# A change to a kernel

A Trainium2 kernel in raw Bass. Each change is traced through the code before it is run; then its result is given, and at the end why.

## The inputs

From the reference program:

~~~python
D_MODEL = 1024
BATCH = 1
SEQ = 1024
DEPTH = 1
D_FF = 2816
GLA_HEADS = 4
GLA_DK = D_MODEL // 2
GLA_DV = D_MODEL
GLA_HK = GLA_DK // GLA_HEADS
GLA_HV = GLA_DV // GLA_HEADS
GLA_GATE_RANK = 16
GLA_GATE_NORMALIZER = 16.0
GLA_CHUNK = 64
CONV_DIM = D_MODEL
CONV_WIDTH = 31
SPLIT_SIZES = (GLA_DK, GLA_DK, GLA_DV, GLA_GATE_RANK, GLA_DV, 2 * CONV_DIM, 2 * D_MODEL)
SPLIT_POINTS = tuple(int(s) for s in np.cumsum(SPLIT_SIZES)[:-1])
MIX_IN_WIDTH = int(sum(SPLIT_SIZES))
EPS = 1e-6
kernel_name = "hybrid_gla_conformer_conv_macaron"
_drawn_inputs = setup_inputs
def setup_inputs(seed: int = 0) -> dict:
    key = jax.random.key(seed)
    ks = jax.random.split(key, 24)
    f32 = jnp.float32
    L = DEPTH
    def nrm(k, shape, scale):
        return jax.random.normal(k, shape, f32) * scale
    def gain(k, shape):
        return 1.0 + 0.05 * jax.random.normal(k, shape, f32)
    return {
        "x": jax.random.normal(ks[0], (BATCH, SEQ, D_MODEL), f32),
        "ffn1_pre_g": gain(ks[1], (L, D_MODEL)),
        "ffn1_w_in": nrm(ks[2], (L, D_MODEL, 2 * D_FF), D_MODEL ** -0.5),
        "ffn1_w_out": nrm(ks[3], (L, D_FF, D_MODEL), D_FF ** -0.5),
        "ffn1_post_g": gain(ks[4], (L, D_MODEL)),
        "mix_pre_g": gain(ks[5], (L, D_MODEL)),
        "w_mix_in": nrm(ks[6], (L, D_MODEL, MIX_IN_WIDTH), D_MODEL ** -0.5),
        "gla_w_gate_up": nrm(ks[7], (L, GLA_GATE_RANK, GLA_DK), GLA_GATE_RANK ** -0.5),
        "gla_b_gate": nrm(ks[8], (L, GLA_DK), 0.1),
        "gla_norm_g": gain(ks[9], (L, GLA_HV)),
        "gla_w_proj": nrm(ks[10], (L, GLA_DV, D_MODEL), GLA_DV ** -0.5),
        "conv_dw_w": nrm(ks[11], (L, CONV_WIDTH, CONV_DIM), CONV_WIDTH ** -0.5),
        "conv_dw_b": nrm(ks[12], (L, CONV_DIM), 0.02),
        "conv_ln_g": gain(ks[13], (L, CONV_DIM)),
        "conv_ln_b": nrm(ks[14], (L, CONV_DIM), 0.02),
        "conv_w_proj": nrm(ks[15], (L, CONV_DIM, D_MODEL), CONV_DIM ** -0.5),
        "w_mix_out": nrm(ks[16], (L, D_MODEL, D_MODEL), D_MODEL ** -0.5),
        "mix_post_g": gain(ks[17], (L, D_MODEL)),
        "ffn2_pre_g": gain(ks[18], (L, D_MODEL)),
        "ffn2_w_in": nrm(ks[19], (L, D_MODEL, 2 * D_FF), D_MODEL ** -0.5),
        "ffn2_w_out": nrm(ks[20], (L, D_FF, D_MODEL), D_FF ** -0.5),
        "ffn2_post_g": gain(ks[21], (L, D_MODEL)),
    }
def setup_inputs(seed=0):
    import zlib
    import numpy as np
    out = dict(_drawn_inputs(seed))
    spreads = {}
    factors = {'conv_dw_b': 2.878, 'conv_ln_b': 5.617, 'ffn2_post_g': 3.473}
    for name, (base, spread) in spreads.items():
        noise = np.random.default_rng([zlib.crc32(name.encode()), seed]).standard_normal(out[name].shape)
        drawn = base * np.exp(spread * noise) if base else spread * noise
        out[name] = __import__('jax').numpy.asarray(drawn.astype(out[name].dtype))
    for name, factor in factors.items():
        out[name] = (out[name] * factor).astype(out[name].dtype)
    return out
~~~

## The kernel

This version passes the check below. Parts that the changes do not touch are left out, as marked.

~~~python
import concourse.bass as bass
from concourse import mybir
from contextlib import ExitStack
D, SEQ, DFF = 1024, 1024, 2816
HEADS, DK, DV, RANK = 4, 128, 256, 16
TAPS = 31
EPS = 1e-6
P = 128
KT = D // P
TT = SEQ // P
HALF = SEQ // 2
FB = DFF // P
# ... lines 13 to 116 left out
def build(nc, x, ffn1_w_in, ffn1_w_out, ffn1_post_g, w_mix_in, gla_w_gate_up, gla_w_proj, conv_w_proj,
# ... lines 118 to 139 left out
    with ctx:
# ... lines 141 to 182 left out
        T2 = at("T2_out", 22, [P, NM, HALF])
        B12 = at("B12_out", 64, [P, NM, HALF])
        f_raw = at("f_raw", 144, [P, RAWS, 2, HALF])
        f_h = [at(f"f_h{r}", kb, [P, 2, HALF], FR) for r, kb in enumerate((160, 168, 176, 104))]
        f_l = [at(f"f_l{r}", kb, [P, 2, HALF], FR) for r, kb in enumerate((164, 172, 180, 108))]
        glrT = at("glrT", 112, [2 * RANK, SEQ])
        b_sb = at("b_sb", 116, [P, SEQ])
        q_sb = at("q_sb", 120, [P, SEQ])
        k_sb = at("k_sb", 124, [P, SEQ])
        R = at("R", 128, [P, 3, SEQ])
        ON = at("ON", 128, [P, TT, DV])
        qb = at("qb", 140, [P, SEQ])
        kdT = at("kdT", 144, [P, SEQ])
        v_sb = at("v_sb", 148, [P, TT, DV])
        og = at("og", 156, [P, 2, SEQ])
        S_sb = at("S_sb", 164, [P, TT, DV])
        A_sb = at("A_sb", 172, [P, TT, P])
        ub = at("ub", 176, [P, 2, SEQ + TAPS - 1])
        c_out = at("c_out", 184.25, [P, SEQ])
        ot_out = at("ot_out", 188.25, [P, SEQ])
        tmp = at("tmp", 192.25, [P, 2, 2, 512])
        wgu = at("wgu", 200.5, [2 * RANK, P])
        junk_o = at("junk_o", 202.5, [P, DV])
        CB = at("CB", 144, [P, KT, SEQ])
        OTF = [[at(f"OTF{half}{k}", kb, [P, HALF]) for k, kb in enumerate(kbs)] for half, kbs in enumerate((
            (112, 114, 116, 118, 120, 122), (124, 126, 136, 138, 176, 178)))]
        sq = at("sq", 176, [P, 2, SEQ])
        gt = at("gt", 184, [P, 2, 2, 512])
        mt = at("mt", 192.25, [P, 2, 2, 512])
        vr = at("vr", 200.25, [P, 2, 512])
        ident = at("ident", 204.25, [P, P])
        masks = at("masks", 204.75, [P, 8, P], U8)
        cw = at("cw", 205.75, [P, 8 * TAPS])
        cols = at("cols", 206.75, [P, 64])
        el = at("el", 207, [P, TT])
        st = at("st", 207.0625, [P, 32])
        half_c = at("half_c", 207.1875, [P, 8])
        one_c = at("one_c", 207.25, [P, 1])
        ones_m = at("ones_m", 207.3125, [P, P])
        PU = nc.alloc_psum_tensor("PU", [P, 2, 2, 512], F32)
        PG = nc.alloc_psum_tensor("PG", [P, 2, 1024], F32)
        GL, CACC = PG[:, 0, :], PG[:, 1, :]
        BANK = {"X": [PU[:, p, 0, :] for p in range(2)], "Y": [PU[:, p, 1, :] for p in range(2)],
                "Z": [PG[:, p, 0:512] for p in range(2)], "W": [PG[:, p, 512:1024] for p in range(2)]}
        TB = {f: [BANK["Z"][0], BANK["W"][0], BANK["X"][0], BANK["Y"][0]] if f in ("T3", "T4") else
              [BANK["Z"][0], BANK["W"][0], BANK["W"][1], BANK["Y"][1]] for f in FILLS}
        OUTB = [[PG[:, 0, 0:512], PG[:, 0, 512:1024]], [PG[:, 1, 0:512], PG[:, 1, 512:1024]],
                [PU[:, 0, 0, :], PU[:, 0, 1, :]], [PU[:, 1, 0, :], PU[:, 1, 1, :]]]
        XB = [PU[:, 0, 0, :], PU[:, 0, 1, :], PU[:, 1, 1, :], PU[:, 1, 0, :]]
        YB = [PG[:, 0, 0:512], PG[:, 0, 512:1024], PG[:, 1, 0:512], PG[:, 1, 512:1024]]
        MIXB = [OUTB[0], OUTB[1], OUTB[3], OUTB[2]]
        def form_source(name, par):
            if name in ("S1", "S2", "S4"):
                return s_sum[:, ("S1", "S2", "S4").index(name), :, :]
            return {"A11": pw[:, par, 0, 0:4, :], "A12": pw[:, par, 0, 4:8, :],
                    "S3": pw[:, par, 1, 0:4, :], "A21": pw[:, par, 1, 0:4, :], "A22": pw[:, par, 1, 4:8, :]}[name]
# ... lines 239 to 244 stand in the diff
        w_hi, w_lo = sem("w_hi"), sem("w_lo")
        o_full = [sem("o_full0"), sem("o_full1")]
        o_hi, o_lo = sem("o_hi"), sem("o_lo")
        unit_done = sem("unit_done")
        unit_free = [sem("unit_free0"), sem("unit_free1")]
        g_done = sem("g_done")
        g_free = [sem("g_free0"), sem("g_free1")]
        h_hi, h_lo = sem("h_hi"), sem("h_lo")
        gate_full = [sem("gate_full0"), sem("gate_full1")]
        up_full = [sem("up_full0"), sem("up_full1")]
        form_sum, form_hi, form_lo, p_done = sem("form_sum"), sem("form_hi"), sem("form_lo"), sem("p_done")
        p1_taken, taken, gated0, gated1 = sem("p1_taken"), sem("taken"), sem("gated0"), sem("gated1")
        hid_ready, s_part = sem("hid_ready"), sem("s_part")
        e_stored, o_stored, s_stored = sem("e_stored"), sem("o_stored"), sem("s_stored")
        tr_done, x_hi, x_lo, t12_sum, t34_sum = [sem(n) for n in ("tr_done", "x_hi", "x_lo", "t12_sum", "t34_sum")]
        f_full = [sem(f"f_full{r}") for r in range(RAWS)]
        b12_full = [sem(f"b12_full{part}") for part in range(3)]
        t_sum, f_hi, f_lo, step_done, o_done, o_drained = [sem(n) for n in (
            "t_sum", "f_hi", "f_lo", "step_done", "o_done", "o_drained")]
        ident_in, mask_in, const_set, cols_in, taps_in = [sem(n) for n in (
            "ident_in", "mask_in", "const_set", "cols_in", "taps_in")]
        xt_in = [[sem(f"xt_in{half}{i}") for i in range(len(c))] for half, c in enumerate(XT_PARTS)]
        w0_in, w0_ready, xsq, xsq_sum, x_var, x_eps, x_rstd, x_diag, x_rows, row_copied = [sem(n) for n in (
            "w0_in", "w0_ready", "xsq", "xsq_sum", "x_var", "x_eps", "x_rstd", "x_diag", "x_rows", "row_copied")]
        g_scaled, g_half, x_norm, x_t = sem("g_scaled"), sem("g_half"), sem("x_norm"), sem("x_t")
        x_full = [sem(f"x_full{b}") for b in range(3)]
        sq_half, half_eps, pre_half = sem("sq_half"), sem("half_eps"), sem("pre_half")
        gb_full, sq1, rs1, post_a, x_new = [sem(n) for n in ("gb_full", "sq1", "rs1", "post_a", "x_new")]
        pre_mul, gain_in = sem("pre_mul"), sem("gain_in")
        x_stored = [sem(f"x_stored{t}") for t in range(TT)]
        sq2, rs2, xn_ready, xt_hi, pow_in = [sem(n) for n in ("sq2", "rs2", "xn_ready", "xt_hi", "pow_in")]
        wgu_full, lg_act, la_done, b_done, d_ready, e_ready, t_ready = [sem(n) for n in (
            "wgu_full", "lg_act", "la_done", "b_done", "d_ready", "e_ready", "t_ready")]
        qb_exp, qb_ready, el_ready, state_step, gla_zero = [sem(n) for n in (
            "qb_exp", "qb_ready", "el_ready", "state_step", "gla_zero")]
        o_sq, o_rs, pool_mul, conv_step, conv_free, ot_stored = [sem(n) for n in (
            "o_sq", "o_rs", "pool_mul", "conv_step", "conv_free", "ot_stored")]
        gate_stored = [sem("gate_stored0"), sem("gate_stored1")]
        c_stored = [sem("c_stored0"), sem("c_stored1")]
        ot_full = [sem("ot_full0"), sem("ot_full1")]
# ... lines 285 to 290 stand in the diff
        y_done, y_drained = sem("y_done"), sem("y_drained")
        out_stored = sem("out_stored")
        block = ctx.enter_context(nc.Block())
        @block.sync
        def _(sp):
            def raw(s, par, parts):
                if isinstance(s, int) and s < 2:
                    sp.wait_ge(t_sum, 3 * NM)
                else:
                    sp.wait_ge(w_lo, s - 1)
                for dst, src in parts:
                    sp.dma_start(dst, src).then_inc(raw_full[par], 16)
            def two_blocks(s, par, va, ca, vb, cb):
                raw(s, par, [(w_raw[:, par, :, 0:P], va[:, :, ds(ca, P)]),
                             (w_raw[:, par, :, P:2 * P], vb[:, :, ds(cb, P)])])
            def one_block(s, par, va, ca):
                raw(s, par, [(w_raw[:, par, 0:4, 0:P], va[:, 0:4, ds(ca, P)]),
                             (w_raw[:, par, 4:8, 0:P], va[:, 4:8, ds(ca, P)])])
            def wide(s, par, va, ca):
                raw(s, par, [(w_raw[:, par, 0:4, :], va[:, 0:4, ds(ca, 2 * P)]),
                             (w_raw[:, par, 4:8, :], va[:, 4:8, ds(ca, 2 * P)])])
            def oraw(n):
                if n >= 2:
                    sp.wait_ge(o_lo, n - 1)
                sp.dma_start(o_raw[:, n % 2, :], omv[:, OUT_KS[n], :]).then_inc(o_full[n % 2], 16)
            def residual(q, src, t):
                buf = xt_c[q][:, :] if t % 3 == 2 else xt[:, t % 3, :]
                sp.dma_start(buf, src[:, t, :]).then_inc(x_full[t % 3], 16)
            def store_x(q, dst, done, t):
                sp.wait_ge(x_new, 8 * q + t + 1)
                sp.dma_start(dst[:, t, :], FACC[:, t * D:(t + 1) * D]).then_inc(done[t], 16)
            def post_gain(q, g):
                sp.dma_start(gB[q][:, :], g[0, :].partition_broadcast(P)).then_inc(gb_full, 16)
            def pre_gain(g):
                sp.dma_start(gP[:, :], g[0, :].partition_broadcast(P)).then_inc(gain_in, 16)
            def load_xt(half, part):
                a, b = XT_PARTS[half][part]
                sp.dma_start(XT[:, xt_piece(half, a), a % 4:a % 4 + b - a, :],
                             xt_c_in[half, a:b, :, :].rearrange("k p t -> p k t")).then_inc(xt_in[half][part], 16)
            def gate_raw(par, wv, j):
                sp.dma_start(pw[:, par, 0, :, :], wv[:, :, ds(j * P, P)]).then_inc(gate_full[par], 16)
            def up_raw(par, wv, j):
                sp.dma_start(pw[:, par, 1, :, :], wv[:, :, ds(DFF + j * P, P)]).then_inc(up_full[par], 16)
            def pair_raw(n, j, par, wv):
                if n == 0 and isinstance(j, int) and j == 2:
                    sp.wait_ge(gate_full[0], 16)
                    sp.wait_ge(up_full[0], 16)
                else:
                    sp.wait_ge(form_lo, forms_done(n, j - 2, "A22"))
                gate_raw(par, wv, j)
                up_raw(par, wv, j)
            def store_even(n, m, src):
                sp.wait_ge(hid_ready, N_H * n + 4 * m + 2)
                sp.dma_start(f_d[ds(m, 1), :, F_A11, :].rearrange("a p t -> p (a t)"), src).then_inc(e_stored, 16)
            def store_odd_front():
                sp.wait_ge(hid_ready, 4)
# ... lines 347 to 444 left out
                s = S_HEAD + 8 * h
                par = [(S_HEAD + j) % 2 for j in range(8)]
                if first:
                    two_blocks(s + J_QK, par[J_QK], wmv, C_Q + h * DK, wmv, C_K + h * DK)
                    sp.wait_ge(g_done, G_N1B + 4)
                else:
                    one_block(s + J_OG0, par[J_OG0], wmv, C_OG + h * DV)
                    one_block(s + J_OG1, par[J_OG1], wmv, C_OG + h * DV + P)
                    sp.wait_ge(g_done, G_HEAD + 16 * h - 15)
                for part in range(2):
                    sp.dma_start(wgu[part * RANK:(part + 1) * RANK, :], gla_w_gate_up[0, :, ds(h * DK, DK)])\
                        .then_inc(wgu_full, 16)
                if not first:
                    store_c(h - 1, 0)
                    two_blocks(s + J_QK, par[J_QK], wmv, C_Q + h * DK, wmv, C_K + h * DK)
                wide(s + J_V, par[J_V], wmv, C_V + h * DV)
                if not first:
                    for d in range(2):
                        store_ot(h - 1, d)
                two_blocks(s + J_CA, par[J_CA], wmv, C_UA + 2 * h * P, wmv, C_UB + 2 * h * P)
                two_blocks(s + J_CB, par[J_CB], wmv, C_UA + (2 * h + 1) * P, wmv, C_UB + (2 * h + 1) * P)
                if not first:
                    store_c(h - 1, 1)
                for a, j in ((0, J_G0), (1, J_G1)):
                    two_blocks(s + j, par[j], wmv, C_GA + (2 * h + a) * P, wmv, C_GB + (2 * h + a) * P)
            def store_ot(h, d):
                sp.wait_ge(g_free[d], G_HEAD // 2 + 8 * h + 8)
                sp.dma_start(ot_d[ds(2 * h + d, 1), :, :].rearrange("a p t -> p (a t)"), ot_out[:, :])\
                    .then_inc(ot_stored, 16)
            def store_c(h, a):
                sp.wait_ge(conv_free, 2 + 2 * h + a + 1)
                sp.dma_start(c_d[ds(2 * h + a, 1), :, :].rearrange("a p t -> p (a t)"), c_out[:, :])\
                    .then_inc(c_stored[a], 16)
            head(0, True)
            with sp.Fori(1, HEADS) as h:
                head(h, False)
            wide(S_GP, S_GP % 2, wgv, 0)
            wide(S_GP + 1, (S_GP + 1) % 2, wgv, 2 * P)
            sp.wait_ge(ot_stored, 32 * (HEADS - 1))
            sp.wait_ge(g_done, G_HEAD + 16 * (HEADS - 1) + H_DIAG + 1)
            store_c(HEADS - 1, 0)
            for half in range(2):
                for k in range(OT_EARLY):
                    sp.dma_start(OTF[half][k][:, :], ot_d[k, :, half * HALF:(half + 1) * HALF]).then_inc(ot_full[half], 16)
            sp.wait_ge(g_done, G_HEAD + 16 * (HEADS - 1) + H_O + 2)
            for a in range(2):
                sp.wait_ge(c_stored[a], 16 * (HEADS - 1))
            for k in range(KT - 2):
                sp.dma_start(CB[:, CPLACE[k], :], c_d[k, :, :]).then_inc(c_early, 16)
            wide(S_GP + 2, S_GP % 2, wgv, 4 * P)
            sp.wait_ge(c_stored[0], 16 * HEADS)
            sp.wait_ge(ot_lo, 2 * KT)
            sp.dma_start(CB[:, CPLACE[KT - 2], :], c_d[KT - 2, :, :]).then_inc(c_late, 16)
            wide(S_GP + 3, (S_GP + 1) % 2, wgv, 6 * P)
            sp.wait_ge(conv_free, 2 + 2 * HEADS)
            for a in range(2):
# ... lines 501 to 513 stand in the diff
                    wide(S_CP, S_CP % 2, wcv, 0)
            wide(S_CP + 1, (S_CP + 1) % 2, wcv, 2 * P)
            for i in range(4):
                for half in range(2):
                    n = 2 * i + half
                    if n < 2:
                        sp.wait_ge(m_stored[half], 64)
                    else:
                        sp.wait_ge(mm_t, n - 1)
                    gates(n, 1)
                    sp.dma_start(mt[:, half, :, :],
                                 m_d[2 * i:2 * i + 2, :, half * HALF:(half + 1) * HALF].rearrange("a p t -> p a t"))\
                        .then_inc(mt_full[half], 16)
                s = S_CP + i + 1
                if i == 0:
                    sp.wait_ge(sq_sum, KT - 1)
                    oraw(0)
                    oraw(1)
                elif i < 3:
                    wide(s, s % 2, wcv, (i + 1) * 2 * P)
            oraw(2)
            sp.wait_ge(mm_t, 7)
            residual(1, x1_d, 0)
            sp.wait_ge(mm_t, 8)
            oraw(3)
            post_gain(1, mix_post_g)
            oraw(4)
            residual(1, x1_d, 1)
            oraw(5)
            residual(1, x1_d, 2)
            oraw(6)
            pre_gain(ffn2_pre_g)
            oraw(7)
            gate_raw(0, w2v, 0)
            up_raw(0, w2v, 0)
            gate_raw(1, w2v, 1)
            up_raw(1, w2v, 1)
            for t in range(TT):
                store_x(1, x2_d, x_stored, t)
                if t + 3 < TT:
                    residual(1, x1_d, t + 3)
            hidden_phase(1, w2v, o2v)
            for t in range(TT):
                sp.wait_ge(x_stored[t], 32)
            out_phase(1, o2v, 2, ffn2_post_g, x2_d, outv, [out_stored] * TT)
            sp.wait_ge(out_stored, 16 * TT)
        @block.tensor
        def _(pe):
            def dense(dst, hi, lo, xh, xl, ks=range(KT), ready=None, halfway=None):
                for n, k in enumerate(ks):
                    if halfway and n == KT // 2:
                        halfway()
                    if ready and n in ready:
                        pe.wait_ge(*ready[n])
                    pe.matmul(dst, hi(k), xh(k), start=(n == 0), stop=False)
                    pe.matmul(dst, hi(k), xl(k), start=False, stop=False)
                    last = pe.matmul(dst, lo(k), xh(k), start=False, stop=(n == KT - 1))
                return last
            def unit(u, p, s, par, half, nblk, ready=None, ks=range(KT), halfway=None):
                pe.wait_ge(w_lo, s + 1)
                if not (isinstance(u, int) and u == 0):
                    pe.wait_ge(unit_free[p], u)
                tok = slice(half * HALF, (half + 1) * HALF)
                for b in range(nblk):
                    col = slice(b * P, (b + 1) * P)
                    last = dense(PU[:, p, b, :], lambda k: w_h[:, par, k, col], lambda k: w_l[:, par, k, col],
                                 lambda k: XH[:, k, tok], lambda k: XL[:, k, tok], ks, None if b else ready, halfway and halfway[b])
                last.then_inc(unit_done, 1)
            def rank_unit(u, half, ready):
                par, tok, cols = S_HEAD % 2, slice(half * HALF, (half + 1) * HALF), slice(0, 2 * RANK)
                pe.wait_ge(w_lo, S_HEAD + 1)
                if u:
                    pe.wait_ge(unit_free[0], u)
                for k in range(KT):
                    if k in ready:
                        pe.wait_ge(*ready[k])
                    pe.matmul(PU[0:2 * RANK, 0, 0, :], w_h[:, par, k, cols], XH[:, k, tok], start=(k == 0), stop=False)
                    pe.matmul(PU[0:2 * RANK, 0, 0, :], w_h[:, par, k, cols], XL[:, k, tok], start=False, stop=(k == KT - 1))
                col = slice(P, 2 * P)
                dense(PU[:, 0, 1, :], lambda k: w_h[:, par, k, col], lambda k: w_l[:, par, k, col],
                      lambda k: XH[:, k, tok], lambda k: XL[:, k, tok]).then_inc(unit_done, 1)
            def v_unit(u, idx, s, par, half):
                pe.wait_ge(w_lo, s + 1)
                pe.wait_ge(unit_free[idx % 2], u)
                for j in range(4):
                    tok = slice((4 * half + j) * P, (4 * half + j + 1) * P)
                    last = dense(PU[:, idx % 2, j // 2, (j % 2) * DV:(j % 2 + 1) * DV],
# ... lines 601 to 615 left out
            def mix_out():
                for p in range(2):
                    g_wait(p, G_CP // 2)
                for n, k in enumerate(OUT_KS):
# ... lines 620 to 623 left out
                    if k < KT - 2:
                        for t in (0, 1, 3, 2) if k == 0 else range(4):
                            if k == 0 and t >= 2:
                                pe.wait_ge(unit_free[3 - t], U_END // 2)
# ... lines 628 to 649 left out
            def u_transposes(u, p0, half, fps=range(4)):
                transposes(lambda p, b: PU[:, p, b, :], unit_free, unit_done, u, p0, half, fps)
# ... lines 652 to 655 left out
            def product(n, name, j, par, slot=None, fills=None):
# ... lines 657 to 664 left out
                elif name == "P1" and not front:
                    pe.wait_ge(taken, taken_by(n, j - 1, "U2"))
                elif name == "P2":
                    pe.wait_ge(p1_taken, C_BASE[n] + j - 1 + n)
                elif name == "P7":
                    pe.wait_ge(taken, taken_by(n, j, "U2"))
                elif name == "P4":
# ... lines 672 to 699 left out
            def x_transposes(n, form):
# ... lines 701 to 708 left out
                for k in range(4):
# ... lines 710 to 712 left out
                    elif form == "T3" and k == 3:
                        pe.wait_ge(hid_ready, N_H * n + 2)
                    elif form != "B11":
# ... lines 716 to 720 left out
            def raw_block(up, half, bank, spread=None):
                dst = BANK[bank][0]
                for k in range(KT):
# ... lines 724 to 728 left out
                    elif k == 0:
# ... lines 730 to 806 left out
            def out_phase(n):
# ... lines 808 to 812 left out
                def bank_free(q, t):
                    if q == 0:
                        pe.wait_ge(taken, T_BASE[n + 1] - (7, 7, 3, 0)[t])
                    elif q == 1:
# ... lines 817 to 850 left out
            def head(h, first):
# ... lines 852 to 889 left out
                def states(half):
                    if half == 0:
                        for p in range(2):
                            pe.wait_ge(unit_free[p], u0 + J_V + 1)
# ... lines 894 to 908 left out
                if first:
# ... lines 910 to 918 left out
                    pe.wait_ge(unit_free[0], U_HEAD // 2 + 2)
# ... lines 920 to 965 left out
            def gp_part(half, b, ks, order=None):
# ... lines 967 to 969 left out
                for n, k in enumerate(ks):
                    if order is not None:
                        pe.wait_ge(ot_lo, order + n + 1)
                    dst = PU[:, half, b, :]
# ... lines 974 to 979 left out
            pe.wait_ge(unit_free[0], U_GP // 2)
            gp_part(0, 0, early, 0)
            gp_part(0, 1, early)
            pe.wait_ge(unit_free[1], U_GP // 2)
# ... lines 984 to 1026 left out
        def _(act):
# ... lines 1028 to 1035 left out
            def ohi(n):
# ... lines 1037 to 1040 left out
                elif k == 5:
                    act.wait_ge(w_lo, S_CP + 4)
                elif k == 6:
                    act.wait_ge(mm_t, 8)
                elif k == 7:
# ... lines 1046 to 1091 left out
            def u_fill(u, gain, half, fps=range(4)):
                fill(lambda p, b: PU[:, p, b, :], unit_done, u, gain, half, fps)
            def g_fill(g, gain, half):
                fill(lambda p, b: PG[:, p, b * 512:(b + 1) * 512], g_done, g, gain, half)
            def form(n, name, j, par, slot=None, freed=None):
# ... lines 1097 to 1100 left out
                elif name in ("A21", "A22"):
# ... lines 1102 to 1131 left out
            def hidden_pair(n, j, par, ahead, extra=None, copy=True):
                def following(name):
# ... lines 1134 to 1136 left out
                    elif extra and name in extra:
# ... lines 1138 to 1155 left out
            def xt_fill(form):
# ... lines 1157 to 1159 left out
                for k in range(4):
                    if form[0] == "B":
                        act.wait_ge(x_norm, fills_of(0, form) + k + 1)
                    elif k == 0:
# ... lines 1164 to 1236 left out
            def step_hi(n, l):
# ... lines 1238 to 1244 left out
                elif l < SETS:
# ... lines 1246 to 1257 left out
            def out_phase(n, q):
                for l in range(2, N_L):
# ... lines 1260 to 1262 left out
                    if n == 0:
                        if l in (64, 66, 68, 70):
                            square2(l // 2 - 32, 8, junk[0])
                        elif l == 65:
                            hi(0, 32, None)
                        elif l == 72:
# ... lines 1269 to 1302 left out
            def to_gate(h, k, half):
# ... lines 1304 to 1309 left out
                A(tmp[:, half, :, :], PU[:, half, :, :], ACT.Sigmoid).then_inc(unit_free[half], 1)
                act.wait_ge(unit_free[half], U_HEAD // 2 + 8 * h + j + 1)
                act.dma_start(gate_d[:, ds(2 * h + k, 1), :, half * HALF:(half + 1) * HALF]
                              .rearrange("a f p t -> p (a f) t"), tmp[:, half, :, :]).then_inc(gate_stored[half], 16)
            def head(h, first, final):
# ... lines 1315 to 1322 left out
                def to_tmp(j, half, turn, gated):
# ... lines 1324 to 1328 left out
                    A(tmp[:, half, 0, :], PU[:, half, gated, :], ACT.Sigmoid)
                    A(tmp[:, half, 1, :], PU[:, half, 0, :], ACT.Copy).then_inc(unit_free[half], 1)
# ... lines 1331 to 1334 left out
                if first:
                    def og_tmp(half, d, muls):
# ... lines 1337 to 1339 left out
                        bank = PU[:, d, 1 - d, :]
                        A(tmp[:, d, 0, :], bank, ACT.Sigmoid)
                        op = A(tmp[:, d, 1, :], bank, ACT.Copy)
                        if d == 0:
                            op = A(glrT[:, half * HALF:(half + 1) * HALF], PU[0:2 * RANK, 0, 0, :], ACT.Copy)
                        op.then_inc(unit_free[d], 1)
# ... lines 1346 to 1369 left out
                for half in range(2):
                    tok = slice(half * HALF, (half + 1) * HALF)
                    act.wait_ge(unit_done, u0 + 2 * J_QK + half + 1)
                    A(q_sb[:, tok], PU[:, half, 0, :], ACT.Copy, scale=DK ** -0.5)
                    A(k_sb[:, tok], PU[:, half, 1, :], ACT.Copy).then_inc(unit_free[half], 1)
# ... lines 1375 to 1378 left out
                def values(half):
                    act.wait_ge(unit_done, u0 + 2 * J_V + half + 1)
                    A(v_sb[:, 4 * half:4 * half + 4, :], PU[:, half, :, :].rearrange("p a (b n) -> p (a b) n", b=2),
                      ACT.Copy).then_inc(unit_free[half], 1)
# ... lines 1383 to 1436 left out
            def store_m(e, half):
                if e == 0:
                    act.wait_ge(m_ready, half + 1)
                else:
                    act.wait_ge(unit_free[half], U_GP // 2 + e + 1)
                act.dma_start(m_d[2 * e:2 * e + 2, :, half * HALF:(half + 1) * HALF].rearrange("a p t -> p a t"),
                              (gt if e else mt)[:, half, :, :]).then_inc(m_stored[half], 16)
            for half in range(2):
                act.wait_ge(unit_done, U_GP + half + 1)
                act.wait_ge(gate_stored[half], 32 * HEADS)
                A(mt[:, half, :, :], PU[:, half, :, :], ACT.Copy).then_inc(unit_free[half], 1)
# ... lines 1448 to 1452 left out
            for k in range(KT):
# ... lines 1454 to 1463 left out
                A(sq[:, k % 2, :], CB[:, CPLACE[k], :], ACT.Square).then_inc(sq_ready, 1)
# ... lines 1465 to 1482 left out
            for i in range(4):
# ... lines 1484 to 1488 left out
                elif i == 3:
# ... lines 1490 to 1513 left out
        def _(dve):
            TT_, STT, TS = dve.tensor_tensor, dve.scalar_tensor_tensor, dve.tensor_scalar
            posts = [0]
            def post(t, q):
# ... lines 1518 to 1523 left out
                if t in POOL_TILES:
                    dve.wait_ge(pre_mul, multiplied(q, t))
                    STT(f, f, r, res, ALU.mult, ALU.add).then_inc(x_new, 1)
# ... lines 1527 to 1529 left out
                STT(f, f, r, gB[q][:, :], ALU.mult, ALU.mult).then_inc(post_a, 1)
                dve.wait_ge(post_a, posts[0])
                TT_(f, f, res, ALU.add).then_inc(x_new, 1)
            def gain_half(t, q, c):
# ... lines 1534 to 1539 left out
                TT_(FACC[:, f:f + HALF], FACC[:, f:f + HALF], gB[q][:, c * HALF:(c + 1) * HALF], ALU.mult)\
                    .then_inc(pre_half, 1)
            def post_halves(t, q):
# ... lines 1543 to 1547 left out
                STT(f, f, st[:, 4 + t % 4:5 + t % 4], res, ALU.mult, ALU.add).then_inc(x_new, 1)
            def fill(banks, free, gain, half, hi0, fps=range(4)):
                for fp in fps:
                    for fi in range(2):
                        f = 2 * fp + fi
                        dve.wait_ge(xt_hi, hi0 + 8 * half + f + 1)
                        last = STT(XL[:, f, half * HALF:(half + 1) * HALF], banks(fp % 2, fi),
                                   cols[:, gain + f:gain + f + 1], XH[:, f, half * HALF:(half + 1) * HALF],
                                   ALU.mult, ALU.subtract)
                    last.then_inc(free[fp % 2], 1)
            def u_fill(gain, half, hi0, fps=range(4)):
                fill(lambda p, b: PU[:, p, b, :], unit_free, gain, half, hi0, fps)
# ... lines 1560 to 1566 left out
            def pre(t):
# ... lines 1568 to 1571 left out
                STT(f, f, st[:, 20 + t % 4:21 + t % 4], gP[:, :], ALU.mult, ALU.mult).then_inc(xn_ready, 1)
# ... lines 1573 to 1588 left out
            def sums(n, j, par, pairs):
# ... lines 1590 to 1596 left out
                elif n:
# ... lines 1598 to 1621 left out
            def hidden1(n, j, par):
# ... lines 1623 to 1626 left out
                elif n or not isinstance(j, int) or j > 1:
                    dve.wait_ge(o_stored, 16 * NM * n + 16 * pair_of(j) + O_EXTRA)
                TT_(hid[:, par, 1, :], u2[:, par, :], u4[:, par, :], ALU.mult).then_inc(hid_ready, 1)
            def hidden0(n, j, par):
                dve.wait_ge(gated0, FB * n + j + 1)
                dve.wait_ge(taken, taken_by(n, j, "C21"))
                TT_(hid[:, par, 0, :], u3[:, par, :], sb1[:, par, :], ALU.mult).then_inc(hid_ready, 1)
            def whole_hidden(n, half):
# ... lines 1635 to 1637 left out
                TT_(buf, BANK["Y"][0], buf, ALU.mult).then_inc(hid_ready, 1)
# ... lines 1639 to 1695 left out
            def step_sum(n, l):
# ... lines 1697 to 1705 left out
                elif name == "P6":
                    dve.wait_ge(t_sum, N_TSUM * n + m + 1)
                    op = TT_(T2[:, m, :], b, T1[:, m, :], ALU.subtract)
                elif name == "P7":
# ... lines 1710 to 1727 left out
            def drain(n, name, t):
# ... lines 1729 to 1735 left out
                elif name == "P6":
                    dve.wait_ge(o_drained, base + t + 1)
                    op = TT_(c21, bank, c11, ALU.add)
                elif name == "P5":
                    dve.wait_ge(o_drained, base + DRAINED["P6"] + t + 1)
                    op = TT_(c12, bank, c21, ALU.add)
                elif name == "P7":
# ... lines 1743 to 1745 left out
                elif name == "P4":
                    dve.wait_ge(o_drained, base + DRAINED["P7"] + 2 * t + 2)
                    op = TT_(c21, bank, c21, ALU.add)
                elif name == "P3":
# ... lines 1750 to 1778 left out
            def w0_scale(i):
# ... lines 1780 to 1782 left out
                TT_(w, w, g.to_broadcast([P, k.stop - k.start, P]), ALU.mult).then_inc(w0_ready, 1)
# ... lines 1784 to 1792 left out
            def x_diagonal(half):
                dve.wait_ge(x_rstd, half + 1)
                for c in range(4):
                    last = TS(diag_x[:, half, c * P:(c + 1) * P], ident[:, :], st[:, 8 * half + 4 + c:8 * half + 5 + c],
                              float(D), ALU.mult, ALU.mult)
                last.then_inc(x_diag, 1)
            def g_scale(half):
                dve.wait_ge(row_copied, half + 1)
                dve.wait_ge(p_done, products_done(0, 0, f"G0{half}"))
                TT_((sb1, u3)[half][:, 0, :], BANK["XZ"[half]][0], x_row[:, half, :], ALU.mult).then_inc(g_scaled, 1)
            def xt_norm(form):
# ... lines 1804 to 1806 left out
                elif form == "B21":
                    dve.wait_ge(p_done, products_done(0, 0, "U00"))
                for k in range(4):
                    x = XT[:, XT_PIECE[form], k, :]
                    STT(norm_place(form)[:, k, :], x, cols[:, V_FFN1 + k0 + k:V_FFN1 + k0 + k + 1], BANK["YW"[half]][1], ALU.mult, ALU.mult)\
# ... lines 1812 to 1817 left out
            def xt_sum(form):
# ... lines 1819 to 1823 left out
                elif form == "T2":
                    dve.wait_ge(p_done, products_done(0, 0, "U01"))
                    dve.wait_ge(x_t, 1)
                elif form == "T4":
# ... lines 1828 to 1833 left out
            def raw_hidden(half):
                dve.wait_ge((gated0, gated1)[half], 1)
                buf = (sb1, u3)[half][:, 0, :]
                TT_(buf, BANK["YW"[half]][1], buf, ALU.mult).then_inc(g_half, 1)
                dve.wait_ge(g_half, half + 1)
                dve.wait_ge(p_done, products_done(0, 0, f"U0{half}"))
                TT_(E[:, half, :], BANK["YW"[half]][0], buf, ALU.mult).then_inc(hid_ready, 1)
            def pair_hidden(half):
# ... lines 1842 to 1844 left out
                TT_(buf, BANK["YW"[half]][1], buf, ALU.mult).then_inc(hid_ready, 1)
# ... lines 1846 to 1939 left out
            def taps(h, a, first, last, result=c_out):
                per = 2 * TAPS - 1
                for w in range(first, last):
                    tap = cw[:, ds(8 * w + a + 2 * h, 1)]
                    for half in range(2):
# ... lines 1945 to 1947 left out
                        if w == 0:
                            dve.wait_ge(pool_mul, 8 * h + 6 + 2 * a)
                            op = TS(CACC[:, tok], src, tap, cols[:, ds(V_CB + a + 2 * h, 1)], ALU.mult, ALU.add)
                        else:
# ... lines 1952 to 1957 left out
                            op = STT(dst, src, tap, CACC[:, tok], ALU.mult, ALU.add)
                        op.then_inc(conv_step if n < per else conv_free, 1)
            def out_gate(h, d, dst):
# ... lines 1961 to 1964 left out
                STT(dst[:, :] if dst is ot_out else dst[:, d, :], GL, cols[:, V_GN + d:V_GN + d + 1], og[:, d, :],
                    ALU.mult, ALU.mult).then_inc(g_free[d], 1)
            def head(h, first):
# ... lines 1968 to 1982 left out
                def times(m):
                    dve.wait_ge(e_ready, 8 * h + m + 1)
                    r = R[:, m % 3, :]
                    if m == 0:
                        TT_(r, r, k_sb[:, :], ALU.mult).then_inc(t_ready, 1)
# ... lines 1988 to 1990 left out
                    TT_(rv[:, :, 1, :], rv[:, :, 1, :], qv[:, :, 1, :], ALU.mult)
                    TT_(rv[:, :, 0, :], rv[:, :, 0, :], kv[:, :, 0, :], ALU.mult).then_inc(t_ready, 1)
# ... lines 1993 to 2022 left out
                for c in range(TT):
                    tok = slice(c * P, (c + 1) * P)
                    last = dve.tensor_tensor_scan(b_sb[:, tok], one_c[:, 0:1].to_broadcast([P, P]), R[:, 1, tok], 0.0,
                                                  ALU.mult, ALU.add)
# ... lines 2027 to 2029 left out
                    minus(m)
                for half in range(2):
                    dve.wait_ge(unit_free[half], un + J_QK + 1)
                for m in range(3):
                    times(m)
                dve.wait_ge(qb_exp, h + 1)
                TT_(qb[:, :], qb[:, :], q_sb[:, :], ALU.mult).then_inc(qb_ready, 1)
                dve.wait_ge(g_done, g0 + H_KT + 1)
                minus(3)
                times(3)
                select(0)
                minus(4)
                select(1)
                minus(5)
                times(4)
                times(5)
                select(2)
                minus(6)
                select(3)
                minus(7)
                times(6)
                times(7)
                select(4)
                select(5)
                taps(h, 0, 0, 8)
                select(6)
                taps(h, 0, 8, 18)
                select(7)
                taps(h, 0, 18, 26)
                def chain(first, last):
                    n = first - first // 4
                    for c in range(first, last):
                        if c in (0, 4):
                            dve.wait_ge(g_done, g0 + H_ST + c // 4 + 1)
                        if c == 4:
                            dve.wait_ge(g_free[0], gf + 6)
                        elif c:
                            dve.wait_ge(state_step, 5 * h + n)
                        op = STT(S_sb[:, c + 1, :], S_sb[:, c, :], el[:, c:c + 1], GL[:, (c % 4) * DV:(c % 4 + 1) * DV],
                                 ALU.mult, ALU.add)
                        if c in (3, 6):
                            op.then_inc(g_free[c // 4], 1)
                        else:
                            op.then_inc(state_step, 1)
                            n += 1
                dve.wait_ge(el_ready, h + 1)
                if not first:
                    dve.wait_ge(ot_stored, 32 * h)
                chain(0, 4)
                taps(h, 0, 26, TAPS)
                chain(4, 7)
                taps(h, 1, 0, 20)
            head(0, True)
            with dve.Fori(1, HEADS) as h:
                head(h, False)
            for d in range(2):
# ... lines 2086 to 2099 stand in the diff
            dve.wait_ge(c_late, 16)
            dve.wait_ge(c_sum, KT - 3)
            TT_(vrf, vrf, c_tile(KT - 2), ALU.add).then_inc(c_sum, 1)
            dve.wait_ge(conv_free, 2 + 2 * HEADS)
            dve.wait_ge(c_sum, KT - 2)
            TT_(vrf, vrf, c_tile(KT - 1), ALU.add).then_inc(c_sum, 1)
# ... lines 2106 to 2112 stand in the diff
                    dve.wait_ge(sq_sum, k - 1)
                TT_(vrf, vrf, sq[:, k % 2, :], ALU.add).then_inc(sq_sum, 1)
            dve.wait_ge(g_done, G_LN + 2)
            for k in range(KT):
                if k < KT - 1:
                    v = c_tile(k).rearrange("p (a n) -> p a n", a=2)
                    TT_(v, v, PG[:, :, 0:512], ALU.subtract).then_inc(centred, 1)
                else:
                    for half in range(2):
                        v = CB[:, CPLACE[k], half * HALF:(half + 1) * HALF]
# ... lines 2123 to 2129 stand in the diff
            TS(st[:, 0:TT], PG[:, 0, 0:TT], EPS, None, ALU.add).then_inc(g_free[0], 1)
            gated(2, 1)
            dve.wait_ge(rs_ready, 1)
            for c in range(TT):
                last = TS(vr[:, c // 4, (c % 4) * P:(c % 4 + 1) * P], ident[:, :], st[:, 8 + c:9 + c], float(D),
                          ALU.mult, ALU.mult)
            last.then_inc(diag_ready, 1)
            dve.wait_ge(g_done, G_LN + 4)
            for k in range(KT):
                TT_(c_tile(k), c_tile(k), PG[:, 1, :], ALU.mult).then_inc(scaled if k < KT - 1 else g_free[1], 1)
            gated(3, 0)
            for half in range(2):
                for n, k in enumerate(CT_KS):
                    tok = slice(half * HALF, (half + 1) * HALF)
                    dve.wait_ge(xt_hi, 32 + 8 * half + n + 1)
                    TT_(XL[:, k, tok], CB[:, CPLACE[k], tok], XH[:, k, tok], ALU.subtract).then_inc(ct_lo, 1)
                if half == 0:
                    gated(3, 1)
            for i in range(4):
# ... lines 2149 to 2155 stand in the diff
                    TT_(hf[:, :, :], gt[:, half, :, :], mt[:, half, :, :], ALU.add).then_inc(mm_t, 1)
                    dve.wait_ge(h_hi, n + 1)
                    k = slice(2 * i, 2 * i + 2)
                    TT_(HW[half][:, k, 1, :], hf[:, :, :], HW[half][:, k, 0, :], ALU.subtract).then_inc(h_lo, 1)
            for t in range(4):
                mix_drain(0, t)
            post(0, 1), post(1, 1), pre(0), post(2, 1), pre(1), post(3, 1), pre(2), pre(3)
            mix_drain(1, 0), post(4, 1)
            mix_drain(1, 1), pre(4), post(5, 1)
            mix_drain(1, 2), pre(5), post(6, 1)
            mix_drain(1, 3)
            x_rest(1, "B11")
            pre(6)
            x_rest(1, "B21")
            post(7, 1)
            pre(7)
            front_rest(1)
            hidden_phase(1)
            out_phase(1, 2)
            drain(1, "P2", 0), gain_half(4, 2, 0)
            for t in range(1, 4):
                drain(1, "P2", t), post_halves(3 + t, 2), gain_half(4 + t, 2, 0)
            post_halves(7, 2)
        @block.gpsimd
        def _(pool):
            PT, PS = pool.tensor_tensor, pool.tensor_scalar
            def lo(s, par, nblk=2):
                pool.wait_ge(w_hi, s + 1)
                c = slice(0, nblk * P)
                PT(w_l[:, par, :, c], w_raw[:, par, :, c], w_h[:, par, :, c], ALU.subtract).then_inc(w_lo, 1)
            def form_rest(n, name, j, par, slot=None):
                pool.wait_ge(form_hi, forms_done(n, j, name))
                i = SLOTS.index(slot or name)
                PT(ws[:, i, 1, :, :], form_source(name, par), ws[:, i, 0, :, :], ALU.subtract).then_inc(form_lo, 1)
            def front_forms(n, first, last):
                for name, j, slot, freed in FRONT_W[first:last]:
                    form_rest(n, name, j, j, slot)
            def quarter(t, part):
                return FACC[:, t * D + part * HALF:t * D + (part + 1) * HALF]
            def t3_sum(n, t):
                pool.wait_ge(t12_sum, t + 1)
                pool.wait_ge(tr_done, 12)
                PT(quarter(t + 4, 0), quarter(t + 4, 1), quarter(t + 4, 0), ALU.subtract).then_inc(t34_sum, 1)
            def t4_sum(n, t):
                pool.wait_ge(t12_sum, 4 + t + 1)
                PT(quarter(t, 1), quarter(t, 1), quarter(t + 4, 1), ALU.subtract).then_inc(t34_sum, 1)
            def front_rest(n):
                front_forms(n, 6, 7)
                for t in range(4):
                    t3_sum(n, t)
                front_forms(n, 7, 9)
                for t in range(4):
                    t4_sum(n, t)
                front_forms(n, 9, 11)
            def x_pow(half):
                pool.wait_ge(x_eps, half + 1)
# ... lines 2212 to 2250 left out
            def rstd(src, dst, n, scale, pows, done, eps=EPS):
                pool.nop(nofuse=True)
                PS(src, src, scale, eps, ALU.mult, ALU.add).then_inc(pow_in, 1)
                pool.wait_ge(pow_in, pows)
                PT(dst, src, half_c[:, 0:n], ALU.pow).then_inc(done, 1)
            def rs(kind, t, q0, pows):
                j = t % 4
                if kind == 1:
# ... lines 2259 to 2263 left out
                    if t in POOL_TILES:
                        f = FACC[:, t * D:(t + 1) * D]
                        pool.wait_ge(gb_full, 2 * q0 + 16)
                        PT(f, f, gB[q0 // 8][:, :], ALU.mult).then_inc(pre_mul, 1)
# ... lines 2268 to 2272 left out
            def rs_early(t, q):
                j = 24 + t % 4
                pool.wait_ge(sq_half, 4 * (q // 2) + t - 3)
                PS(st[:, j:j + 1], st[:, j:j + 1], 1.0, 4.0 * EPS, ALU.mult, ALU.add).then_inc(half_eps, 1)
# ... lines 2277 to 2319 left out
            def head(h, first, final):
# ... lines 2321 to 2324 left out
                def og_mul(d, half, p, n):
                    pool.wait_ge(unit_free[p], n)
                    PT(og[:, d, half * HALF:(half + 1) * HALF], tmp[:, p, 0, :], tmp[:, p, 1, :], ALU.mult)\
# ... lines 2328 to 2344 left out
                for a, j in ((0, J_CA), (1, J_CB)):
                    pool.wait_ge(conv_free, 2 * h + a + 1)
                    for half in range(2):
                        pool.wait_ge(unit_free[half], un + j + 1)
                        PT(ub[:, a, TAPS - 1 + half * HALF:TAPS - 1 + (half + 1) * HALF], tmp[:, half, 0, :],
                           tmp[:, half, 1, :], ALU.mult).then_inc(pool_mul, 1)
# ... lines 2351 to 2430 left out
~~~

## The check

Each version is built for the chip and then run in the instruction-level simulator with its race detector on. The run must end, and the outputs must be finite and agree with the reference within bounds. A version can fail by a data race, a semaphore race, a deadlock, NaN or inf, wrong values, a read of memory that it has not written, or a refusal by the build. The simulator fills memory that was never written with NaN and refuses most reads of bytes that still belong to an earlier tile. The race detector takes semaphore waits and drains, with what follows from them, as order. Queue order serves between TensorE's matmuls and transposes, except in the row-tile case below; on another engine it does not order a compute instruction's write after an earlier compute instruction's read, whatever the distance. It also counts as data races, when nothing orders them, two engines on one PSUM bank and 32-partition quadrant, reads included; two matmuls from different row tiles of one tiling mode into one bank and quadrant; and two Pool instructions in which different Q7 cores both read or both write the same 16 partitions, the cores being counted from each operand's start partition. A wait on an engine's compute instruction covers its earlier compute instructions. Most reads of SBUF or PSUM bytes last written under another tensor's name are refused, padding included.

## Change 1, to the kernel above

~~~diff
--- before.py
+++ after.py
@@ -239,6 +239,8 @@
         def norm_place(form):
             places = {"B11": XN0[:, :, :], "B12": XN[:, 0, :, :], "B22": XN[:, 1, :, :]}
             return places[form] if form in places else XT[:, XT_PIECE[form], :, :]
+        def gate_place(e, half):
+            return sq[:, half, :].rearrange("p (a t) -> p a t", a=2) if e == 1 else gt[:, half, :, :]
         def sem(name):
             return ctx.enter_context(nc.semaphore(name))
         raw_full = [sem("raw_full0"), sem("raw_full1")]
@@ -285,6 +287,7 @@
         ot_lo, ct_lo, c_early, c_late, c_sum = [sem(n) for n in ("ot_lo", "ct_lo", "c_early", "c_late", "c_sum")]
         m_ready, centred, sq_ready, sq_sum, rs_ready, diag_ready, scaled, c_act, mm_t = [sem(n) for n in (
             "m_ready", "centred", "sq_ready", "sq_sum", "rs_ready", "diag_ready", "scaled", "c_act", "mm_t")]
+        second_full = [sem("second_full0"), sem("second_full1")]
         gt_full = [sem("gt_full0"), sem("gt_full1")]
         mt_full = [sem("mt_full0"), sem("mt_full1")]
         m_stored = [sem("m_stored0"), sem("m_stored1")]
@@ -501,13 +504,12 @@
                 sp.wait_ge(gate_stored[a], 32 * HEADS)
             def gates(n, which):
                 f, half = n // 2 * 2, n % 2
-                sp.dma_start(gt[:, n % 2, :, :],
+                second = which == 0 and n // 2 == 1
+                sp.dma_start(gate_place(1, half) if second else gt[:, half, :, :],
                              gate_d[which, f:f + 2, :, half * HALF:(half + 1) * HALF].rearrange("a p t -> p a t"))\
-                    .then_inc(gt_full[n % 2], 16)
+                    .then_inc((second_full if second else gt_full)[half], 16)
             for n in range(8):
-                if 2 <= n < 4:
-                    sp.wait_ge(m_ready, n - 1)
-                elif n >= 4:
+                if n >= 4:
                     sp.wait_ge(m_stored[n % 2], 16 * (n // 2))
                 gates(n, 0)
                 if n == 3:
@@ -2086,14 +2088,19 @@
                 out_gate(HEADS - 1, d, og)
             taps(HEADS - 1, 1, 20, TAPS, CB[:, CPLACE[KT - 1], :])
             def gated(e, half):
-                dve.wait_ge(gt_full[half], 16 * (e + 1))
+                if e == 1:
+                    dve.wait_ge(second_full[half], 16)
+                else:
+                    dve.wait_ge(gt_full[half], 16 * max(e, 1))
                 if e == 0:
                     m = mt[:, half, :, :]
                     dve.wait_ge(unit_free[half], U_GP // 2 + 1)
                     TT_(m, m, gt[:, half, :, :], ALU.mult).then_inc(m_ready, 1)
                     return
                 dve.wait_ge(unit_done, U_GP + 2 * e + half + 1)
-                TT_(gt[:, half, :, :], PU[:, half, :, :], gt[:, half, :, :], ALU.mult).then_inc(unit_free[half], 1)
+                if e == 1:
+                    dve.wait_ge(m_ready, half + 1)
+                TT_(gt[:, half, :, :], PU[:, half, :, :], gate_place(e, half), ALU.mult).then_inc(unit_free[half], 1)
             vrf = vr[:, :, :].rearrange("p a n -> p (a n)")
             def c_tile(k):
                 return CB[:, CPLACE[k], :]
@@ -2106,7 +2113,6 @@
             gated(0, 0)
             gated(0, 1)
             gated(1, 0)
-            gated(1, 1)
             def square_sum(k):
                 dve.wait_ge(sq_ready, k + 1)
                 if k > 1:
@@ -2123,7 +2129,9 @@
                         TT_(v, v, PG[:, half, 0:512], ALU.subtract).then_inc(g_free[half], 1)
                 if k >= 2:
                     square_sum(k - 1)
-                if k == 5:
+                if k == 1:
+                    gated(1, 1)
+                elif k == 5:
                     gated(2, 0)
             square_sum(KT - 1)
             dve.wait_ge(g_done, G_LN + 3)
@@ -2149,7 +2157,7 @@
                 for half in range(2):
                     n = 2 * i + half
                     dve.wait_ge(unit_done, U_CP + n + 1)
-                    dve.wait_ge(gt_full[half], 64 + 16 * (i + 1))
+                    dve.wait_ge(gt_full[half], 48 + 16 * (i + 1))
                     TT_(gt[:, half, :, :], PU[:, half, :, :], gt[:, half, :, :], ALU.mult).then_inc(unit_free[half], 1)
                     dve.wait_ge(unit_free[half], U_CP // 2 + i + 1)
                     dve.wait_ge(mt_full[half], 16 * (i + 1))
~~~

### Trace

1. The diff in order.
- `gate_place(e, half)`: for `e == 1` it names `sq[:, half, :]` viewed as [P, 2, 512]; otherwise `gt[:, half]`.
- New semaphores `second_full[0]` and `second_full[1]`.
- `gates`: loads n = 2, 3 of `which == 0` go to `sq` and count on `second_full`.
- SP loop: the `m_ready, n - 1` wait before n = 2, 3 is gone.
- `gated`: new waits (`second_full` for e = 1, `16 * max(e, 1)` otherwise), a new `m_ready` wait for e = 1, and the gate operand may be `sq`.
- `gated(1, 1)` moves from before the centring loop to after its k = 1 trip.
- Last loop: `gt_full` base 64 becomes 48.

2. Shapes and place. `sq` is [P, 2, SEQ] float32 at 176 KiB, 8 KiB long, so half 0 is 176 to 180 and half 1 is 180 to 184. The view `"p (a t) -> p a t", a=2` gives [P, 2, 512], matching both the DRAM source of two blocks by 512 tokens and `PU[:, half, :, :]`. The DVE operation has one PSUM input, one SBUF input and an SBUF output, all from partition 0. That is legal. No SBUF is added. The two semaphores join a visible list of roughly 150; this is only an approximate count, since `RAWS` and `XT_PARTS` are unprinted.

3. Who owned 176 to 184 before the early DMA? `ub` starts at 176 and runs past 184; `OTF[1][4]` and `OTF[1][5]` lie at 176 and 178; `CB` ends at 144 + 32 = 176, so it only touches. `gt` begins at 184. SP has already passed `sp.wait_ge(ot_lo, 2 * KT)`, that is 16, the ot low parts of both halves, each of which follows its high part. It has also passed `sp.wait_ge(conv_free, 2 + 2 * HEADS)`, the last tap of the last head, so the `ub` reads are over. The Pool writes of `ub` precede those taps. Both old owners are closed for n = 2 and n = 3 without the removed `m_ready` wait.

4. Did the removed wait protect anything else? It kept the second load from overwriting `gt[:, half]` while `gated(0, half)` read it. That destination is now `sq`. The remaining writer of `gt[:, half]` at e = 1 is DVE itself, and it waits `m_ready, half + 1`: value 1 for half 0, value 2 for half 1. `gated(0, 0)` and `gated(0, 1)` increment in that order. The write after the read is closed by this wait.

5. Counts of `gt_full[0]`. Loads: n = 0 gives 16, n = 4 gives 32, n = 6 gives 48. `gated(0, 0)` waits 16 * max(0, 1) = 16, `gated(2, 0)` waits 32, `gated(3, 0)` waits 48. The four `which = 1` loads reach 64, 80, 96 and 112; the last loop waits 48 + 16 = 64 at i = 0, 96 at i = 2, 112 at i = 3. Half 1 is the same. `second_full[half]` has one load and one wait of 16.

6. Can two loads in flight share a `gt_full` count? n = 4 waits `m_stored[0]` 32: the stores of e = 0 and e = 1. Store e = 1 waits `unit_free[0]` at U_GP // 2 + 2, which is `gated(1, 0)`, itself after `gated(0, 0)` waited for load 0. So load 0 landed first. n = 6 waits 48, behind `gated(2, 0)`. The full multiples of 16 are never mixed, and `gt` is stored before it is refilled.

7. `sq` against the squares, half 0. ACT first writes `sq[:, 0, :]` with Square of tile 2 after that tile has been centred. `gated(1, 0)` is issued on DVE ahead of the first `centred` increment, and a wait on an engine's compute instruction covers its earlier compute instructions. The ACT wait itself is in lines 1454 to 1463, left out, but the square reads the centred tile, so this order is what the passing code needs too.

8. Half 1. At k = 1 DVE issues `TT_(v, v, PG...).then_inc(centred, 1)`, value 2, and only afterwards `gated(1, 1)`, which reads `sq[:, 1, :]`. Does Square of tile 1, into `sq[:, 1, :]`, wait for that read? `centred >= 2` alone would not cover it. The printed `store_m(1, 1)` makes ACT wait `unit_free[1]` at U_GP // 2 + 2, which `gated(1, 1)` increments. If that call stands ahead of the second square, the write is ordered after the read. The calls are in the omitted lines 1448 to 1452 or inside the loop. In the old order all four gated products preceded centring, and SP needs store (1, 1) before load n = 5, so an early call is the natural place. The printed lines neither close nor establish a race here.

9. Could the later `gated(1, 1)` form a cycle? Before it DVE waits `g_done, G_LN + 2`, the mean on PE. PE unit (2, 1) needs `unit_free[1]` from `gated(1, 1)`. A cycle exists only if PE issues that unit ahead of the mean; its order is in lines 984 to 1026, left out. `gated(2, 1)` is consumed only after the `g_free[0]` operation, late in the variance work, and `gated(2, 0)` at k = 5, which suits units placed after the mean. ACT waiting in `store_m(1, 1)` needs only DVE trips 0 and 1. Those trips call no `square_sum`, since it begins at k = 2, so ACT and DVE do not wait on each other there.

10. SP progress. n = 5 needs `m_stored[1]` 32, hence `gated(1, 1)`, which needs load 3, already issued. `gated(2, 0)` at k = 5 needs load 4 and store (1, 0). n = 4 stands before n = 5, so load 4 does not wait for the moved product. `wide(S_CP, ...)` at n == 3 also comes first. No circle.

11. Values. e = 1 still multiplies projection blocks by gate blocks 2 and 3, and its output still goes to `gt`, which `store_m` reads for nonzero e. After `gated(1, 1)` nothing reads gates from `sq`; `square_sum` takes data that ACT wrote under the same name. No NaN or stale name arises.

12. Weighing. Counts, earlier owners, shapes and values close. The riskiest new access is the DVE read of `sq[:, 1, :]` after `centred` reaches 2; the line that would close it is `act.wait_ge(unit_free[half], U_GP // 2 + e + 1)` in `store_m`, placed ahead of the second square. A race there is the main alternative, a PE cycle the second. The forecast is a pass with real doubt.

Verdict before the run: it passes the check (chance of passing: 62 in 100).

### Result

The version passed the check. It also gave the right result on a Trainium2 chip.

## Why change 1 passed

A near version failed with a semaphore race:

~~~text
SemaphoreRace: DVE (I-12862) waits for semaphore $243 gt_full0 >= 16, which can be met by SP (I-855) (incremented it to 16) and also by SP (I-857) (incremented it to 32): on hardware the wait may pass after either.
~~~

From that version to this one:

~~~diff
--- before.py
+++ after.py
@@ -288,4 +288,5 @@
         m_ready, centred, sq_ready, sq_sum, rs_ready, diag_ready, scaled, c_act, mm_t = [sem(n) for n in (
             "m_ready", "centred", "sq_ready", "sq_sum", "rs_ready", "diag_ready", "scaled", "c_act", "mm_t")]
+        second_full = [sem("second_full0"), sem("second_full1")]
         gt_full = [sem("gt_full0"), sem("gt_full1")]
         mt_full = [sem("mt_full0"), sem("mt_full1")]
@@ -504,7 +505,8 @@
             def gates(n, which):
                 f, half = n // 2 * 2, n % 2
-                sp.dma_start(gate_place(n // 2, half),
+                second = which == 0 and n // 2 == 1
+                sp.dma_start(gate_place(1, half) if second else gt[:, half, :, :],
                              gate_d[which, f:f + 2, :, half * HALF:(half + 1) * HALF].rearrange("a p t -> p a t"))\
-                    .then_inc(gt_full[n % 2], 16)
+                    .then_inc((second_full if second else gt_full)[half], 16)
             for n in range(8):
                 if n >= 4:
@@ -2087,5 +2089,8 @@
             taps(HEADS - 1, 1, 20, TAPS, CB[:, CPLACE[KT - 1], :])
             def gated(e, half):
-                dve.wait_ge(gt_full[half], 16 * (e + 1))
+                if e == 1:
+                    dve.wait_ge(second_full[half], 16)
+                else:
+                    dve.wait_ge(gt_full[half], 16 * max(e, 1))
                 if e == 0:
                     m = mt[:, half, :, :]
@@ -2153,5 +2158,5 @@
                     n = 2 * i + half
                     dve.wait_ge(unit_done, U_CP + n + 1)
-                    dve.wait_ge(gt_full[half], 64 + 16 * (i + 1))
+                    dve.wait_ge(gt_full[half], 48 + 16 * (i + 1))
                     TT_(gt[:, half, :, :], PU[:, half, :, :], gt[:, half, :, :], ALU.mult).then_inc(unit_free[half], 1)
                     dve.wait_ge(unit_free[half], U_CP // 2 + i + 1)
~~~

The place most easily broken is the count behind `gated(0, half)`. With `sp.wait_ge(m_ready, n - 1)` removed, nothing on SP holds load n = 2 until the product that uses load n = 0, so both loads can be in flight; n = 1 and n = 3 pair the same way.

The near version gave both loads `.then_inc(gt_full[n % 2], 16)`. Its message says a DVE wait for `gt_full0 >= 16` can be met by SP I-855 or by SP I-857. These are likely loads n = 0 and n = 2, and the wait likely that of `gated(0, 0)`. The DMA page states the rule: a DMA's 16 is made of separate engine completions, so a second DMA in flight can fill the first one's count.

Here `(second_full if second else gt_full)[half]` splits them. `gt_full[0]` gets 16 from n = 0, then 32 only from n = 4, whose issue waits `m_stored[0]` at 32, behind both early products. `second_full[0]` gets one 16 and has one wait. The later thresholds drop with the moved load: `16 * max(e, 1)` gives 16, 32 and 48, and `48 + 16 * (i + 1)` gives 64 to 112.

Storage is apart too: load n = 2 fills `sq`, and the product's write to `gt` waits `m_ready, half + 1`.

The trace in hindsight. The forecast was right. Steps 5 and 6 decided it: one load and one wait on `second_full[half]`, and load n = 4 held by `m_stored[0]` at 32, so no two loads in flight share `gt_full[0]`. Step 4 treated the removed wait as buffer protection only; its role in ordering the counts is closed in step 6, yet step 12 did not rank it as the main risk.

Step 7 rested in part on left-out lines for the ACT wait. Steps 8 and 9 left open the order of `store_m(1, 1)` before the second square and the PE order around the mean. The simulator pass settles both for this program: neither a race nor a deadlock was reported. The right result on the chip is a separate result.

To carry over. When a change gives an early DMA its own buffer and drops the wait before it, check whether that wait also kept two DMAs on one semaphore apart. If the load moves to its own semaphore, recount every later threshold on the old one.
